# A change to a kernel

A Trainium2 kernel in raw Bass. Each change is traced through the code before it is run; then its result is given, and at the end why.

## The inputs

From the reference program:

~~~python
D_MODEL = 1024
BATCH = 1
SEQ = 512
DEPTH = 2
CHUNK = 64
N_META = 16
N_MIXERS = 2
D_FF = 4 * D_MODEL
EPS = 1e-6
M_HEADS = 8
M_DQK = D_MODEL // (2 * M_HEADS)
M_DV = D_MODEL // M_HEADS
M_QK = M_HEADS * M_DQK
M_V = M_HEADS * M_DV
M_IN = 2 * M_QK + 2 * M_V + 2 * M_HEADS
M_CHUNK = 64
A_HEADS = 8
A_DH = D_MODEL // (2 * A_HEADS)
A_DV = 2 * A_DH
Q_BLOCK = 128
SUBLN_EPS = 1e-5
N_MLSTM = (DEPTH + 1) // 2
N_DIFF = DEPTH // 2
kernel_name = "hybrid_mlstm_diffattn_stream_encoder"
_drawn_inputs = setup_inputs
def setup_inputs(seed: int = 0) -> dict:
    key = jax.random.key(seed)
    ks = jax.random.split(key, 16)
    nrm = jax.random.normal
    f32 = jnp.float32
    x = nrm(ks[0], (BATCH, SEQ, D_MODEL), f32)
    meta_tokens = nrm(ks[1], (N_META, D_MODEL), f32)
    norm_gains = 1.0 + 0.02 * nrm(ks[2], (DEPTH, 2, D_MODEL), f32)
    mlstm_w_in = nrm(ks[3], (N_MLSTM, D_MODEL, M_IN), f32) * D_MODEL ** -0.5
    ig_bias = 0.1 * nrm(ks[4], (N_MLSTM, M_HEADS), f32)
    fg_bias = jnp.linspace(3.0, 6.0, M_HEADS, dtype=f32)[None, :] + 0.1 * nrm(ks[5], (N_MLSTM, M_HEADS), f32)
    mlstm_b_gate = jnp.concatenate([ig_bias, fg_bias], axis=-1)
    mlstm_head_gain = 1.0 + 0.02 * nrm(ks[6], (N_MLSTM, M_V), f32)
    mlstm_w_out = nrm(ks[7], (N_MLSTM, M_V, D_MODEL), f32) * M_V ** -0.5
    diff_w_in = nrm(ks[8], (N_DIFF, D_MODEL, 3 * D_MODEL), f32) * D_MODEL ** -0.5
    diff_lambda = 0.1 * nrm(ks[9], (N_DIFF, 4, A_DH), f32)
    diff_head_gain = 1.0 + 0.02 * nrm(ks[10], (N_DIFF, A_HEADS * A_DV), f32)
    diff_w_out = nrm(ks[11], (N_DIFF, A_HEADS * A_DV, D_MODEL), f32) * (A_HEADS * A_DV) ** -0.5
    mlp_w_up = nrm(ks[12], (DEPTH, D_MODEL, D_FF), f32) * D_MODEL ** -0.5
    mlp_w_down = nrm(ks[13], (DEPTH, D_FF, D_MODEL), f32) * D_FF ** -0.5
    final_gain = 1.0 + 0.02 * nrm(ks[14], (D_MODEL,), f32)
    return {"x": x, "meta_tokens": meta_tokens, "norm_gains": norm_gains,
            "mlstm_w_in": mlstm_w_in, "mlstm_b_gate": mlstm_b_gate,
            "mlstm_head_gain": mlstm_head_gain, "mlstm_w_out": mlstm_w_out,
            "diff_w_in": diff_w_in, "diff_lambda": diff_lambda,
            "diff_head_gain": diff_head_gain, "diff_w_out": diff_w_out,
            "mlp_w_up": mlp_w_up, "mlp_w_down": mlp_w_down, "final_gain": final_gain}
def setup_inputs(seed=0):
    import zlib
    import numpy as np
    out = dict(_drawn_inputs(seed))
    spreads = {}
    factors = {'mlstm_head_gain': 5.08, 'diff_lambda': 8.0, 'diff_head_gain': 7.245, 'final_gain': 2.853}
    for name, (base, spread) in spreads.items():
        noise = np.random.default_rng([zlib.crc32(name.encode()), seed]).standard_normal(out[name].shape)
        drawn = base * np.exp(spread * noise) if base else spread * noise
        out[name] = __import__('jax').numpy.asarray(drawn.astype(out[name].dtype))
    for name, factor in factors.items():
        out[name] = (out[name] * factor).astype(out[name].dtype)
    return out
~~~

## The kernel

This version passes the check below. Parts that the changes do not touch are left out, as marked.

~~~python
from contextlib import ExitStack
import math
import concourse.bass as bass
from concourse import mybir
ALU = mybir.AluOpType
ACT = mybir.ActivationFunctionType
AX = mybir.AxisListType
F32 = mybir.dt.float32
F32R = mybir.dt.float32r
BF16 = mybir.dt.bfloat16
ds = bass.ds
P = 128
D = 1024
NMETA = 16
X = 512
T = NMETA + X
HALF = T // 2
CB = D // P
FF = 4096
GROUPS = FF // D
HEADS = 8
DQK = 64
GATE_COL = 3072
# ... lines 24 to 32 left out
AHEAD = 2
MISSED = [(7, 6), (14, 12)]
CAME = [(0, 0, 0), (9, 9, 8)]
U_IN0, U_OUT0, U_MLP0 = 0, 24, 32
U_IN1, U_OUT1, U_MLP1 = 96, 120, 128
U_END = 192
ALL = [(0, HALF), (HALF, HALF)]
SEQ = [(NMETA, X)]
B_SUM = 6
# ... lines 42 to 53 left out
B_Q1 = 3
TILES0 = [(0, 128), (128, 128), (256, 128), (384, 128), (512, 16)]
TILES1 = [(16, 128), (144, 128), (272, 128), (400, 128), (0, 16)]
def wait(eng, sem, value):
    if not isinstance(value, int) or value > 0:
        eng.wait_ge(sem, value)
# ... lines 60 to 68 left out
def exists(h):
    return not isinstance(h, int) or 0 <= h < HEADS
def program(nc, a, out):
    with ExitStack() as ctx:
        cursor = [(nc.sbuf_base + 63) // 64 * 64]
        limit = nc.sbuf_usable_end
        def place(name, shape, dt, where, end):
            size = 2 if dt == BF16 else 4
            for n in shape[1:]:
                size *= n
            size = (size + 31) // 32 * 32
            assert where[0] + size <= end, (name, where[0] + size - end)
            t = nc.alloc_sbuf_tensor_at(name, shape, dt, offset=where[0])
            where[0] += size
            return t
        def new(name, shape, dt=F32):
            return place(name, shape, dt, cursor, limit)
        h = new("h", [P, CB, T])
        y_at = cursor[0]
        yh = new("yh", [P, CB, T], F32R)
        yl = new("yl", [P, CB, T], F32R)
        y_end = a_at = cursor[0]
        ah = new("ah", [P, CB, T], F32R)
        al = new("al", [P, CB, T], F32R)
        a_end = cursor[0]
# ... lines 94 to 96 left out
        tbuf = new("tbuf", [P, T])
        abuf = new("abuf", [P, T])
        acc = new("acc", [P, T])
        rb = new("rb", [P, T])
        ident = new("ident", [P, P])
        ones = new("ones", [P, P])
        causal = new("causal", [P, P])
        head_mean = new("head_mean", [P, P])
        gains = new("gains", [P, 48])
        gain_rows = new("gain_rows", [48, P])
        eps_d = new("eps_d", [P, 1])
        eps_s = new("eps_s", [P, 1])
        bias_i = new("bias_i", [HEADS, 1])
        bias_f = new("bias_f", [64, 1])
        stat = new("stat", [P, 2, 8])
        lam = new("lam", [P, 8])
# ... lines 113 to 118 stand in the diff
        meta_in = place("meta_in", [NMETA, D], F32, w0, limit)
        w0 = [arena]
        qkf, vf0, nf = (place(n, [P, T], F32, w0, limit) for n in ("qkf", "vf0", "nf"))
# ... lines 122 to 127 left out
        gx, gabs, gexp, gln, glf, gone = (place(n, [64, T], F32, w0, a_end)
                                          for n in ("gx", "gabs", "gexp", "gln", "glf", "gone"))
        gi, gb, gu, gm, gnm = (place(n, [HEADS, T], F32, w0, a_end) for n in ("gi", "gb", "gu", "gm", "gnm"))
        graw = place("graw", [P, CB, 16], F32, w0, a_end)
        gwh = place("gwh", [P, CB, 40], F32R, w0, a_end)
        gwl = place("gwl", [P, CB, 40], F32R, w0, a_end)
# ... lines 134 to 136 left out
        vf1 = place("vf1", [P, T], F32, w0, limit)
# ... lines 138 to 140 left out
        vth1 = [place(f"vth1{par}", [P, 5, P], F32, w0, limit) for par in range(2)]
        att = place("att", [P, 4, X], F32, w0, limit)
        att_meta = place("att_meta", [NMETA, X], F32, w0, limit)
        attn = place("attn", [P, 4, T], F32, w0, limit)
# ... lines 145 to 151 stand in the diff
        sqf = place("sqf", [P, D], F32, w0, limit)
        ps = ctx.enter_context(nc.psum_tensor("ps", [P, 8, 512], F32))
        gate_rows = nc.dram_tensor("gate_rows", [2 * HEADS, T], F32).ap()
        def sem(name):
            return ctx.enter_context(nc.semaphore(name))
        def sems(names):
            return [sem(n) for n in names.split()]
# ... lines 159 to 168 stand in the diff
        relu_done, sqa_done, ah_done, a_ready = sems("relu_done sqa_done ah_done a_ready")
        gate_mm, gate_dve, gate_act, u_t, ucol_rd = sems("gate_mm gate_dve gate_act u_t ucol_rd")
        stack_hi, stack_lo, v_t, vth_rd, dpre, dexp, dready, emn_done = sems(
            "stack_hi stack_lo v_t vth_rd dpre dexp dready emn_done")
        s_done, p_ready, pv_done, den_done, num_rd, den_sq, x_rd, ssq_done, t_rd = sems(
# ... lines 174 to 179 stand in the diff
            "qhi_done qlo_done khi_done klo_done v_t1 vt_rd1 meta_t meta_rd")
        pv_done1, pv_rd1, ssq_done1, hln_done1, rs_rd1, z_mul1, zh_rd1 = sems(
            "pv_done1 pv_rd1 ssq_done1 hln_done1 rs_rd1 z_mul1 zh_rd1")
        sc_done = [sem(f"sc_done{c}") for c in range(2)]
        max_done = [sem(f"max_done{c}") for c in range(2)]
# ... lines 185 to 188 left out
        w_in0, w_in1 = a["mlstm_w_in"][0], a["diff_w_in"][0]
        w_out0, w_out1 = a["mlstm_w_out"][0], a["diff_w_out"][0]
        def columns(w, c0, n):
            return w.rearrange("(k p) m -> p k m", p=P)[:, :, ds(c0, n)]
        def halves(t):
            return t.rearrange("p (s n) -> p s n", s=2)
        def banks(u, spans):
            b = 2 * (u % 2)
            return ps[:, b:b + 2, 0:HALF] if len(spans) == 2 else ps[:, u % 4, 0:X]
        def tokens(t, spans):
            return halves(t) if len(spans) == 2 else t[:, NMETA:T]
# ... lines 200 to 214 stand in the diff
                sp.dma_start(raw[:, slot, :, :], src).then_inc(raw_in[slot], 16)
            def load_unit(slot, src, split):
                sp.wait_ge(split_lo, split)
                sp.dma_start(raw[:, slot // 2, :, P * (slot % 2):P * (slot % 2) + P], src).then_inc(unit_in[slot], 16)
            def load_halves(w, c0, c1):
                sp.dma_start(raw[:, 0, :, 0:DQK], columns(w, c0, DQK)).then_inc(unit_in[0], 16)
                sp.dma_start(raw[:, 0, :, DQK:P], columns(w, c1, DQK)).then_inc(half_in, 16)
            def head0(h, split):
# ... lines 223 to 228 stand in the diff
                        sp.dma_start(raw[:, j // 2, :, P * (j % 2):P * (j % 2) + P],
                                     columns(w_in0, h * P + D * j, P)).then_inc(unit_in[j], 16)
            def out_weights(w, base):
                if base == U_OUT0:
                    sp.wait_ge(split_lo, base - 2)
# ... lines 234 to 240 left out
            def mlp(layer, base):
                up = a["mlp_w_up"][layer]
                down = a["mlp_w_down"][layer].rearrange("(g k p) m -> g p k m", k=CB, p=P)
                with sp.Fori(0, GROUPS) as g:
                    for j in range(4):
                        load(j % 2, columns(up, g * D + 256 * j, 256), g * 16 + (base + 2 * j - 2))
                    for j in range(4):
                        src = down[ds(g, 1), :, :, 256 * j:256 * j + 256].rearrange("g p k m -> p (g k) m")
                        load(j % 2, src, g * 16 + (base + 8 + 2 * j - 2))
# ... lines 250 to 258 left out
            mlp(1, U_MLP1)
            for i in range(4):
                sp.wait_ge(fmul, i + 1)
                sp.dma_start(out[0, P * i:P * (i + 1), :], fin[:, i, :]).then_inc(out_sent, 16)
# ... lines 263 to 284 stand in the diff
            pool.wait_ge(gate_sent, 32)
            def step0(hd, par, pair):
# ... lines 287 to 292 left out
                pool.dma_start(nmbc[1 - par][:, :],
                               gate_rows[ds(n1 + HEADS, 1), :].broadcast_to([P, T])).then_inc(nrow_in[1 - par], 16)
                pool.wait_ge(dexp, n1 + 1)
                for c0, w in DIAG:
                    blk = dmat[1 - par][0:w, c0:c0 + w]
# ... lines 298 to 305 stand in the diff
        def _(act):
            def copy(o, i, scale=1.0):
                return nc.scalar.activation(o, i, ACT.Copy, scale=scale)
            def split(u, k, layer):
                if isinstance(u, int) and u >= U_END:
                    return
                if k % 2 == 0:
                    missed = 16 * MISSED[layer][k // 2]
                    act.wait_ge(raw_in[k // 2], (u - k) * 4 + (16 - missed))
                wait(act, unit_done, u - RING + 1)
                copy(wh[:, k, :, :], raw[:, k // 2, :, P * (k % 2):P * (k % 2) + P]).then_inc(split_hi, 1)
            def split_unit(u, j, layer, head):
                act.wait_ge(unit_in[j], head * 16 + (CAME[layer][j] + 1) * 16)
                if layer == 0 and j == 0:
                    act.wait_ge(half_in, head * 16 + 16)
                wait(act, unit_done, u - 2)
                copy(wh[:, j, :, :], raw[:, j // 2, :, P * (j % 2):P * (j % 2) + P]).then_inc(split_hi, 1)
# ... lines 323 to 348 stand in the diff
            nc.scalar.activation(gabs[fg, :], gx[fg, :], ACT.Abs).then_inc(gate_act, 1)
            act.wait_ge(gate_act, 1)
            nc.scalar.activation(gexp[fg, :], gabs[fg, :], ACT.Exp, scale=-1.0).then_inc(gate_act, 1)
            act.wait_ge(gate_act, 2)
            nc.scalar.activation(gln[fg, :], gexp[fg, :], ACT.Ln, bias=1.0).then_inc(gate_act, 1)
# ... lines 354 to 358 left out
            def step0(hd, par, pair):
                n1, nxt = hd + 1, exists(hd + 1)
                first = isinstance(hd, int) and hd < 0
# ... lines 362 to 425 left out
            def up_units(layer, base, g_all, spans, factor=None):
                t0 = spans[0][0]
# ... lines 428 to 434 left out
            def mlp(layer, base, spans):
# ... lines 436 to 445 left out
                for k in range(8):
                    if layer == 0 and k >= 8 - AHEAD:
                        split_unit(U_IN1 + k + AHEAD - 8, k + AHEAD - 8, 1, 0)
                    else:
                        split(last + 8 + k + AHEAD, (k + AHEAD) % 4, layer)
                    if layer == 0:
# ... lines 452 to 461 stand in the diff
                    wait(act, attn_rd, n - 1)
                w = NMETA + P * (i + 1)
                b = B_SC[c]
                src = ps[:, b, 0:w] if i < 3 else ps[:, b:b + 2, 0:HALF]
# ... lines 466 to 475 left out
            def keys_hi(par, c):
                k = kf1[64 * c:64 * c + 64, :]
                copy(khs[1 - par][c][0:64, :], k)
                copy(khs[1 - par][c][64:128, :], k).then_inc(khi_done, 1)
            def step1(hd, par, pair):
                n1 = hd + 1
                if exists(hd - 1):
                    turned(hd - 1, hd * 4 - 1, 3)
# ... lines 484 to 498 stand in the diff
                if exists(hd):
                    for c in range(2):
# ... lines 501 to 554 left out
        def _(dve):
            V = nc.vector
            def split(u, k):
                if isinstance(u, int) and u >= U_END:
                    return
                dve.wait_ge(split_hi, u + 1)
                V.tensor_tensor(wl[:, k, :, :], raw[:, k // 2, :, P * (k % 2):P * (k % 2) + P],
                                wh[:, k, :, :].bitcast(F32), ALU.subtract).then_inc(split_lo, 1)
            def norm_prep(n, b, spans):
                t0 = spans[0][0]
                dve.wait_ge(yh_done, 8 * n + b + 1)
                V.scalar_tensor_tensor(yl[:, b, t0:T], h[:, b, t0:T], gains[:, 8 * n + b:8 * n + b + 1],
                                       yh[:, b, t0:T].bitcast(F32), ALU.mult, ALU.subtract).then_inc(y_ready, 1)
                dve.wait_ge(sq_done, 8 * n + b + 1)
                if b == 0:
                    V.tensor_copy(acc[:, t0:T], abuf[:, t0:T]).then_inc(acc_done, 1)
                else:
                    dve.wait_ge(acc_done, 8 * n + b)
                    V.tensor_tensor(acc[:, t0:T], acc[:, t0:T], abuf[:, t0:T], ALU.add).then_inc(acc_done, 1)
            def scaled(u, k, spans, dest, src=None):
# ... lines 575 to 582 stand in the diff
            dve.wait_ge(gwh_done, 1)
# ... lines 584 to 602 stand in the diff
            V.tensor_scalar(gx[fg, :], gx[fg, :], bias_f[fg, 0:1], None, ALU.add).then_inc(gate_dve, 1)
            dve.wait_ge(gate_act, 3)
            V.scalar_tensor_tensor(glf[ig, :], gx[fg, :], 0.0, gln[fg, :], ALU.min, ALU.subtract).then_inc(gate_dve, 1)
            dve.wait_ge(gate_dve, 5)
            V.tensor_tensor_scan(gb[:, :], gone[ig, :], glf[ig, :], 0.0, ALU.mult, ALU.add).then_inc(gate_dve, 1)
            dve.wait_ge(gate_dve, 6)
            V.tensor_tensor(gu[:, :], gi[:, :], gb[:, :], ALU.subtract).then_inc(gate_dve, 1)
            dve.wait_ge(gate_dve, 7)
            V.tensor_tensor_scan(gm[:, :], gu[:, :], gu[:, :], 0.0, ALU.max, ALU.max).then_inc(gate_dve, 1)
            dve.wait_ge(gate_dve, 8)
            V.tensor_tensor(gnm[:, :], gb[:, :], gm[:, :], ALU.add).then_inc(gate_dve, 1)
            dve.wait_ge(gate_dve, 9)
# ... lines 615 to 625 left out
            def step0(hd, par, pair):
                n1, nxt = hd + 1, exists(hd + 1)
                first = isinstance(hd, int) and hd < 0
# ... lines 629 to 682 left out
            def residual(u, k, b, spans, ready=None, src=None):
                dve.wait_ge(unit_done, u + 1)
                ins = V.tensor_tensor(tokens(h[:, b, :], spans), src or banks(k, spans), tokens(h[:, b, :], spans), ALU.add)
                ins.then_inc(evac, 1)
                if ready is not None:
                    dve.wait_ge(evac, u + 1)
# ... lines 689 to 695 stand in the diff
            def up_units(base, spans, g_all, factor=None):
                t0 = spans[0][0]
                for k in range(8):
                    split(base + (k + AHEAD), (k + AHEAD) % 4)
# ... lines 700 to 712 left out
            def mlp(layer, base, spans):
                g0 = 4 * layer
                up_units(base, spans, g0, factor=2 * layer + 1)
                down_units(base + 8, spans)
                with dve.Fori(1, GROUPS - 1) as g:
                    up_units(g * 16 + base, spans, g + g0)
                    down_units(g * 16 + (base + 8), spans)
                last = base + 16 * (GROUPS - 1)
                up_units(last, spans, g0 + GROUPS - 1)
                for k in range(8):
                    split(last + 8 + k + AHEAD, (k + AHEAD) % 4)
                    residual(last + 8 + k, k, k, spans, ready=layer)
# ... lines 725 to 732 stand in the diff
            dve.wait_ge(lam_dve, 1)
            V.tensor_reduce(lam[:, 0:2], lamv[:, :, :].rearrange("p (a b) d -> p a b d", b=2)[:, :, 0, :], AX.X, ALU.add).then_inc(lam_dve, 1)
            dve.wait_ge(lam_act, 1)
# ... lines 736 to 741 stand in the diff
                    w = NMETA + P * (i + 1)
                    if i < 3:
                        V.tensor_reduce(stat[:, i % 2, c:c + 1], ps[:, B_SC[c], 0:w], AX.X, ALU.max,
# ... lines 745 to 764 left out
            def keys_lo(n1, par, c):
                dve.wait_ge(khi_done, n1 * 2 + (c + 1))
                for b in (0, 64):
                    last = V.tensor_tensor(kls[1 - par][c][b:b + 64, :], kf1[64 * c:64 * c + 64, :],
                                           khs[1 - par][c][0:64, :].bitcast(F32), ALU.subtract)
                last.then_inc(klo_done, 1)
            def step1(hd, par, pair):
                n1 = hd + 1
# ... lines 773 to 779 stand in the diff
                if exists(hd):
                    maxima(hd * 4 + 1, 1)
# ... lines 782 to 806 left out
                if exists(hd - 1):
                    dve.wait_ge(rs_rd1, hd)
# ... lines 809 to 815 stand in the diff
                    V.tensor_tensor(blk(al, hd - 1)[:, NMETA:T], zf[:, :], blk(ah, hd - 1)[:, NMETA:T].bitcast(F32),
                                    ALU.subtract).then_inc(z_ready, 1)
# ... lines 818 to 827 left out
        def _(pe):
            mm = nc.tensor.matmul
            def blocks(u, slot, mh, ml, spans, bank, free, kb0=0, kb1=CB, block_wait=None):
                if kb0 == 0:
                    pe.wait_ge(split_lo, u + 1)
                    wait(pe, evac, free)
                for kb in range(kb0, kb1):
                    if block_wait is not None:
                        block_wait(kb)
                    for n, (w, m) in enumerate(((wh, mh), (wh, ml), (wl, mh))):
                        for s, (t0, w_) in enumerate(spans):
                            last = mm(ps[:, bank + s, 0:w_], w[:, slot, kb, :], m[:, kb, t0:t0 + w_],
                                      start=(kb == 0 and n == 0), stop=(kb == CB - 1 and n == 2))
                if kb1 == CB:
                    last.then_inc(unit_done, 1)
            def unit(u, k, mh, ml, spans, block_wait=None):
                if len(spans) == 2:
# ... lines 845 to 885 stand in the diff
                    pe.wait_ge(p_ready, HEADS)
                blocks(U_OUT0 + k, k, ah, al, ALL, 2 * k, U_OUT0, kb0, kb1, z_block(0))
# ... lines 888 to 897 left out
            def step0(hd, par, pair):
                n1, nxt = hd + 1, exists(hd + 1)
                first = isinstance(hd, int) and hd < 0
                if exists(hd):
                    pe.wait_ge(stack_lo, hd + 1)
                    wait(pe, p_ready, hd)
                    if isinstance(hd, int) and hd == 0:
                        pe.wait_ge(evac, 3)
                    for j, t0, t1, b, c in PIECES:
                        s0, rows = TILES0[j]
                        for m, q in enumerate((qhs[par], qls[par])):
# ... lines 909 to 925 stand in the diff
                    pe.wait_ge(num_rd, hd + 1)
                    weighted(par, None, den_done)
                if nxt:
# ... lines 929 to 946 left out
                if nxt:
                    pe.wait_ge(evac, n1 * 3 + 2)
                    wait(pe, t_rd, n1)
                    for s, (t0, w) in enumerate(TILES0):
# ... lines 951 to 965 stand in the diff
                    for k in range(8):
                        unit(u0 + k, k, yh, yl, spans, y_block(2 * layer + 1) if first and k == 0 else None)
                        if first and k == 0:
                            mean_squares(2 * layer + 1, spans)
                    for k in range(8):
                        unit(u0 + (8 + k), k, ah, al, spans,
                             (lambda kb: pe.wait_ge(a_ready, g * 8 + (kb + 1))) if k == 0 else None)
                group(base, g0, True)
                with pe.Fori(1, GROUPS) as g:
                    group(g * 16 + base, g + g0)
# ... lines 976 to 985 stand in the diff
                for c in range(2):
                    wait(pe, exp_done[c], n)
# ... lines 988 to 1015 left out
            def squares(n):
                pe.wait_ge(pv_rd1, n + 1)
                mm(ps[:, B_PV1, :], head_mean[:, :], abuf[:, NMETA:T], start=True, stop=True).then_inc(ssq_done1, 1)
            def out_part(k, kb0, kb1):
                if kb0 == 0 and k == 2:
                    pe.wait_ge(exp_done[0], 4 * HEADS)
                blocks(U_OUT1 + k, k, ah, al, SEQ, k, U_OUT1, kb0, kb1, z_block(1))
            def step1(hd, par, pair):
                n1, nxt = hd + 1, exists(hd + 1)
                last_head = isinstance(hd, int) and hd == HEADS - 1
# ... lines 1026 to 1031 stand in the diff
                if exists(hd - 1):
                    turn(hd * 4 - 1, 3)
                if nxt:
# ... lines 1035 to 1063 left out
                if exists(hd):
# ... lines 1065 to 1067 left out
                        out_part(0, 5, 6)
                        out_part(1, 0, 1)
                    wait(pe, meta_rd, hd)
# ... lines 1071 to 1094 stand in the diff
                elif last_head:
                    out_part(1, 5, 6)
            heads_loop(pe, 1, step1)
# ... lines 1098 to 1129 left out
~~~

## The check

Each version is built for the chip and then run in the instruction-level simulator with its race detector on. The run must end, and the outputs must be finite and agree with the reference within bounds. A version can fail by a data race, a semaphore race, a deadlock, NaN or inf, wrong values, a read of memory that it has not written, or a refusal by the build. The simulator fills memory that was never written with NaN and refuses most reads of bytes that still belong to an earlier tile. The race detector takes semaphore waits and drains, with what follows from them, as order. Queue order serves between TensorE's matmuls and transposes, except in the row-tile case below; on another engine it does not order a compute instruction's write after an earlier compute instruction's read, whatever the distance. It also counts as data races, when nothing orders them, two engines on one PSUM bank and 32-partition quadrant, reads included; two matmuls from different row tiles of one tiling mode into one bank and quadrant; and two Pool instructions in which different Q7 cores both read or both write the same 16 partitions, the cores being counted from each operand's start partition. A wait on an engine's compute instruction covers its earlier compute instructions. Most reads of SBUF or PSUM bytes last written under another tensor's name are refused, padding included.

## Change 1, to the kernel above

~~~diff
--- before.py
+++ after.py
@@ -113,6 +113,7 @@
         ucol = new("ucol", [P, 5, HEADS])
         neg_row = new("neg_row", [1, P], BF16)
         one_row = new("one_row", [1, 64], BF16)
+        lamv = new("lamv", [P, 4, DQK])
         arena = cursor[0]
         w0 = [arena]
         xin = place("xin", [P, 4, D], F32, w0, limit)
@@ -145,7 +146,6 @@
         es = [[place("e00", [P, T], F32, w0, limit), place("e01", [P, T], F32, w0, limit)],
               [tbuf, place("e11", [P, T], F32, w0, limit)]]
         zf = place("zf", [P, X], F32, w0, limit)
-        lamv = place("lamv", [P, 4, DQK], F32, [a_at], a_end)
         w0 = [arena]
         fin = place("fin", [P, 4, D], F32, w0, limit)
         gfin = place("gfin", [P, D], F32, w0, limit)
@@ -159,10 +159,10 @@
         raw_in = [sem(f"raw_in{i}") for i in range(RAW)]
         mrow_in = [sem(f"mrow_in{i}") for i in range(2)]
         nrow_in = [sem(f"nrow_in{i}") for i in range(2)]
-        x_in, small_in, lamv_in, gfin_in, gate_sent, out_sent = sems("x_in small_in lamv_in gfin_in gate_sent out_sent")
-        consts, ident_made, gain_t, gain_rd, gw_zero, gwh_done, gw_ready = sems(
-            "consts ident_made gain_t gain_rd gw_zero gwh_done gw_ready")
-        x_t, hx_rd, hm_rd = sems("x_t hx_rd hm_rd")
+        small_in, gains_in, meta_come, lamv_in, gfin_in, gate_sent, out_sent = sems("small_in gains_in meta_come lamv_in gfin_in gate_sent out_sent")
+        ones_made, consts, ident_made, gain_t, gain_rd, gw_zero, gwh_done, gw_ready = sems(
+            "ones_made consts ident_made gain_t gain_rd gw_zero gwh_done gw_ready")
+        x_t, hx_rd, meta_t0, hm_rd = sems("x_t hx_rd meta_t0 hm_rd")
         split_hi, split_lo, unit_done, evac = sems("split_hi split_lo unit_done evac")
         h_ready, yh_done, y_ready, sq_done, acc_done, sum_done, ln_done, rb_ready = sems(
             "h_ready yh_done y_ready sq_done acc_done sum_done ln_done rb_ready")
@@ -174,6 +174,7 @@
             "s_done p_ready pv_done den_done num_rd den_sq x_rd ssq_done t_rd")
         lsig, w_done, hln_done, e_done, rs_rd, z_mul, zh_rd, z_ready = sems(
             "lsig w_done hln_done e_done rs_rd z_mul zh_rd z_ready")
+        x_in = [sem(f"x_in{i}") for i in range(4)]
         unit_in = [sem(f"unit_in{i}") for i in range(3)]
         half_in = sem("half_in")
         qhi_done, qlo_done, khi_done, klo_done, v_t1, vt_rd1, meta_t, meta_rd = sems(
@@ -200,15 +201,15 @@
         block = ctx.enter_context(nc.Block())
         @block.sync
         def _(sp):
-            sp.dma_start(xin[:, :, :], a["x"][0].rearrange("(i p) d -> p i d", p=P)).then_inc(x_in, 16)
-            sp.dma_start(meta_in[:, :], a["meta_tokens"]).then_inc(x_in, 16)
-            sp.dma_start(gain_rows[0:32, :], a["norm_gains"].rearrange("l n (c p) -> (l n c) p", p=P)).then_inc(small_in, 16)
-            sp.dma_start(gain_rows[32:40, :], a["mlstm_head_gain"].rearrange("l (c p) -> (l c) p", p=P)).then_inc(small_in, 16)
-            sp.dma_start(gain_rows[40:48, :], a["diff_head_gain"].rearrange("l (c p) -> (l c) p", p=P)).then_inc(small_in, 16)
+            def load_x(j):
+                sp.dma_start(xin[:, :, 256 * j:256 * j + 256],
+                             a["x"][0].rearrange("(i p) d -> p i d", p=P)[:, :, 256 * j:256 * j + 256]).then_inc(x_in[j], 16)
+            load_x(0)
+            sp.dma_start(graw[:, :, :], columns(w_in0, GATE_COL, 16)).then_inc(small_in, 16)
             bg = a["mlstm_b_gate"].rearrange("l (g o) -> (l g) o", o=1)
             sp.dma_start(bias_i[:, :], bg[0:HEADS, :]).then_inc(small_in, 16)
             sp.dma_start(bias_f[FG_ROW:FG_ROW + HEADS, :], bg[HEADS:2 * HEADS, :]).then_inc(small_in, 16)
-            sp.dma_start(graw[:, :, :], columns(w_in0, GATE_COL, 16)).then_inc(small_in, 16)
+            load_x(1)
             def load(slot, src, split=None):
                 if split is not None:
                     sp.wait_ge(split_lo, split)
@@ -223,6 +224,8 @@
                 for j in range(3):
                     if split is not None:
                         sp.wait_ge(split_lo, split + j)
+                    elif j > 0:
+                        load_x(j + 1)
                     if j == 0:
                         load_halves(w_in0, h * DQK, h * DQK + D // 2)
                     else:
@@ -263,22 +266,28 @@
             sp.wait_ge(out_sent, 4 * 16)
         @block.gpsimd
         def _(pool):
-            nc.gpsimd.memset(ones[:, :], 1.0).then_inc(consts, 1)
-            nc.gpsimd.memset(head_mean[:, :], 1.0 / P).then_inc(consts, 1)
+            nc.gpsimd.memset(ones[:, :], 1.0).then_inc(ones_made, 1)
+            pool.wait_ge(ones_made, 1)
+            nc.gpsimd.affine_select(out=ident[:, :], in_=ones[:, :], compare_op=ALU.is_equal, fill=0.0, base=0,
+                                    pattern=[[-1, P]], channel_multiplier=1).then_inc(ident_made, 1)
+            nc.gpsimd.memset(gwh[:, :, :].bitcast(F32), 0.0).then_inc(gw_zero, 1)
+            nc.gpsimd.memset(gwl[:, :, :].bitcast(F32), 0.0).then_inc(gw_zero, 1)
             nc.gpsimd.memset(eps_d[:, :], EPS).then_inc(consts, 1)
             nc.gpsimd.memset(eps_s[:, :], SUBLN_EPS).then_inc(consts, 1)
+            nc.gpsimd.memset(head_mean[:, :], 1.0 / P).then_inc(consts, 1)
             nc.gpsimd.memset(one_row[:, :], 1.0).then_inc(consts, 1)
             nc.gpsimd.memset(neg_row[:, 0:64], NEG).then_inc(consts, 1)
             nc.gpsimd.memset(neg_row[:, 64:P], 0.0).then_inc(consts, 1)
+            nc.gpsimd.affine_select(out=causal[:, :], in_=ones[:, :], compare_op=ALU.is_ge, fill=0.0, base=0,
+                                    pattern=[[1, P]], channel_multiplier=-1).then_inc(consts, 1)
+            for c in range(1, CB):
+                pool.wait_ge(sq_done, c + 1)
+                wait(pool, acc_done, c if c > 1 else 0)
+                nc.gpsimd.tensor_tensor(acc[:, :], abuf[:, :] if c == 1 else acc[:, :], (abuf, tbuf)[c % 2][:, :],
+                                        ALU.add).then_inc(acc_done, 2 if c == 1 else 1)
             nc.gpsimd.memset(gone[:, :], 1.0).then_inc(consts, 1)
-            nc.gpsimd.memset(gwh[:, :, :].bitcast(F32), 0.0).then_inc(gw_zero, 1)
-            nc.gpsimd.memset(gwl[:, :, :].bitcast(F32), 0.0).then_inc(gw_zero, 1)
+            pool.dma_start(lamv[:, :, :], a["diff_lambda"][0:1].broadcast_to([P, 4, DQK])).then_inc(lamv_in, 16)
             pool.wait_ge(consts, 8)
-            nc.gpsimd.affine_select(out=ident[:, :], in_=ones[:, :], compare_op=ALU.is_equal, fill=0.0, base=0,
-                                    pattern=[[-1, P]], channel_multiplier=1).then_inc(ident_made, 1)
-            nc.gpsimd.affine_select(out=causal[:, :], in_=ones[:, :], compare_op=ALU.is_ge, fill=0.0, base=0,
-                                    pattern=[[1, P]], channel_multiplier=-1).then_inc(ident_made, 1)
-            pool.wait_ge(ident_made, 2)
             pool.wait_ge(gate_dve, 10)
             pool.dma_start(gate_rows[0:HEADS, :], gm[:, :]).then_inc(gate_sent, 16)
             pool.dma_start(gate_rows[HEADS:2 * HEADS, :], gnm[:, :]).then_inc(gate_sent, 16)
@@ -298,8 +307,6 @@
                     last = nc.gpsimd.tensor_tensor(blk, blk, causal[0:w, 0:w], ALU.mult)
                 last.then_inc(dready, 1)
             heads_loop(pool, 1, step0, tail=0)
-            pool.wait_ge(unit_done, U_IN1)
-            pool.dma_start(lamv[:, :, :], a["diff_lambda"][0:1].broadcast_to([P, 4, DQK])).then_inc(lamv_in, 16)
             pool.wait_ge(z_ready, 2 * HEADS)
             pool.dma_start(gfin[:, :], a["final_gain"].rearrange("(o d) -> o d", o=1).broadcast_to([P, D])).then_inc(gfin_in, 16)
         @block.scalar
@@ -323,26 +330,30 @@
             def norm_prep(n, b, spans):
                 t0 = spans[0][0]
                 copy(yh[:, b, t0:T], h[:, b, t0:T], gains[:, 8 * n + b:8 * n + b + 1]).then_inc(yh_done, 1)
-                wait(act, acc_done, 8 * n + b)
-                nc.scalar.activation(abuf[:, t0:T], h[:, b, t0:T], ACT.Square).then_inc(sq_done, 1)
-            def norm_factor(n, spans):
+                wait(act, acc_done, 8 * n + b if n > 0 else b - 1)
+                sq = tbuf if n == 0 and b % 2 else abuf
+                nc.scalar.activation(sq[:, t0:T], h[:, b, t0:T], ACT.Square).then_inc(sq_done, 1)
+            def norm_factor(n, spans, bank=B_SUM):
                 act.wait_ge(sum_done, n + 1)
-                src = ps[:, B_SUM:B_SUM + 2, 0:HALF] if len(spans) == 2 else ps[:, B_SUM, 0:X]
+                src = ps[:, bank:bank + 2, 0:HALF] if len(spans) == 2 else ps[:, bank, 0:X]
                 nc.scalar.activation(tokens(rb[:, :], spans), src, ACT.Ln, bias=eps_d[:, 0:1], scale=1.0 / D).then_inc(ln_done, 1)
                 act.wait_ge(ln_done, n + 1)
                 nc.scalar.activation(tokens(rb[:, :], spans), tokens(rb[:, :], spans), ACT.Exp, scale=-0.5).then_inc(rb_ready, 1)
             nc.scalar.preload_act_table_set("natural_log_exp_and_others")
-            for u in range(AHEAD):
-                split_unit(u, u, 0, 0)
+            act.dma_start(gain_rows[0:32, :], a["norm_gains"].rearrange("l n (c p) -> (l n c) p", p=P)).then_inc(gains_in, 16)
+            act.dma_start(gain_rows[32:40, :], a["mlstm_head_gain"].rearrange("l (c p) -> (l c) p", p=P)).then_inc(gains_in, 16)
+            act.dma_start(gain_rows[40:48, :], a["diff_head_gain"].rearrange("l (c p) -> (l c) p", p=P)).then_inc(gains_in, 16)
+            act.dma_start(meta_in[:, :], a["meta_tokens"]).then_inc(meta_come, 16)
+            act.wait_ge(meta_t0, 1)
+            copy(h[:, :, 0:NMETA], ps[:, 7, 0:P].rearrange("p (c t) -> p c t", t=NMETA)).then_inc(hm_rd, 1)
+            act.wait_ge(hm_rd, 1)
+            act.wait_ge(gain_rd, 1)
             for c in range(CB):
-                act.wait_ge(x_t, c + 1)
-                copy(h[:, c, 0:NMETA], ps[:, 4 + c % 2, 0:NMETA]).then_inc(hm_rd, 1)
-                if c == 0:
-                    act.wait_ge(gain_rd, 1)
-                act.wait_ge(hm_rd, c + 1)
                 act.wait_ge(hx_rd, c + 1)
                 norm_prep(0, c, ALL)
-            norm_factor(0, ALL)
+                if c in (1, 3):
+                    split_unit(c // 2, c // 2, 0, 0)
+            norm_factor(0, ALL, 4)
             split_unit(2, 2, 0, 0)
             fg = slice(FG_ROW, FG_ROW + HEADS)
             act.wait_ge(gate_dve, 4)
@@ -452,10 +463,11 @@
                         act.wait_ge(h_ready, base_h(2) + k + 1)
                         norm_prep(2, k, ALL)
             out_product(0, U_OUT0, 1, ALL)
-            mlp(0, U_MLP0, ALL)
-            norm_factor(2, ALL)
             act.wait_ge(lam_dve, 2)
             nc.scalar.activation(lam[:, 2:4], lam[:, 0:2], ACT.Exp).then_inc(lam_act, 1)
+            mlp(0, U_MLP0, ALL)
+            split_unit(U_IN1 + 2, 2, 1, 0)
+            norm_factor(2, ALL)
             def scores(n, i, c):
                 act.wait_ge(max_done[c], n + 1)
                 if c == 0:
@@ -484,15 +496,15 @@
                 if exists(hd):
                     scores(hd * 4, 0, 0)
                     scores(hd * 4, 0, 1)
-                if exists(n1):
-                    split_unit(n1 * 3 + (U_IN1 + 2), 2, 1, n1)
-                elif exists(hd):
-                    act.wait_ge(unit_done, U_OUT1)
-                    split(U_OUT1 + 2, 2, 1)
                 if exists(hd):
                     act.wait_ge(v_t1, hd + 1)
                     copy(vth1[par][:, 0:4, :], ps[:, B_TR1, :].rearrange("p (s e) -> p s e", e=P))
                     copy(vth1[par][0:16, 4, :], ps[0:16, B_TR1 + 1, 0:P]).then_inc(vt_rd1, 1)
+                    if exists(n1):
+                        split_unit(n1 * 3 + (U_IN1 + 2), 2, 1, n1)
+                    else:
+                        act.wait_ge(unit_done, U_OUT1)
+                        split(U_OUT1 + 2, 2, 1)
                 if exists(hd - 1):
                     act.wait_ge(meta_t, hd)
                     copy(att_meta[:, :], ps[0:NMETA, B_TR1, :]).then_inc(meta_rd, 1)
@@ -575,8 +587,13 @@
                 dve.wait_ge(unit_done, u + 1)
                 V.tensor_tensor(tokens(dest, spans), src or banks(k, spans), tokens(rb[:, :], spans), ALU.mult).then_inc(evac, 1)
             dve.wait_ge(gain_t, 1)
-            V.tensor_copy(gains[:, :], ps[:, 7, 0:48]).then_inc(gain_rd, 1)
-            dve.wait_ge(small_in, 6 * 16)
+            V.tensor_copy(gains[:, :], ps[:, 6, 0:48]).then_inc(gain_rd, 1)
+            def x_out(c):
+                dve.wait_ge(x_t, c + 1)
+                V.tensor_copy(h[:, c, NMETA:T], ps[:, 4 + c % 2, :]).then_inc(hx_rd, 1)
+            x_out(0)
+            x_out(1)
+            dve.wait_ge(small_in, 3 * 16)
             dve.wait_ge(gw_zero, 2)
             V.tensor_copy(gwh[:, :, 0:HEADS], graw[:, :, 0:HEADS])
             V.tensor_copy(gwh[:, :, FG_ROW:FG_ROW + HEADS], graw[:, :, HEADS:2 * HEADS]).then_inc(gwh_done, 1)
@@ -584,19 +601,20 @@
             V.tensor_tensor(gwl[:, :, 0:HEADS], graw[:, :, 0:HEADS], gwh[:, :, 0:HEADS].bitcast(F32), ALU.subtract)
             V.tensor_tensor(gwl[:, :, FG_ROW:FG_ROW + HEADS], graw[:, :, HEADS:2 * HEADS],
                             gwh[:, :, FG_ROW:FG_ROW + HEADS].bitcast(F32), ALU.subtract).then_inc(gw_ready, 1)
-            for u in range(AHEAD):
-                split(u, u)
             for c in range(CB):
-                dve.wait_ge(x_t, c + 1)
-                V.tensor_copy(h[:, c, NMETA:T], ps[:, c % 4, :]).then_inc(hx_rd, 1)
-                dve.wait_ge(hx_rd, c + 1)
-                norm_prep(0, c, ALL)
+                dve.wait_ge(yh_done, c + 1)
+                V.scalar_tensor_tensor(yl[:, c, :], h[:, c, :], gains[:, c:c + 1], yh[:, c, :].bitcast(F32),
+                                       ALU.mult, ALU.subtract).then_inc(y_ready, 1)
+                if c + 2 < CB:
+                    x_out(c + 2)
+                if c in (1, 3):
+                    split(c // 2, c // 2)
             ig, fg = slice(0, HEADS), slice(FG_ROW, FG_ROW + HEADS)
             split(2, 2)
             dve.wait_ge(rb_ready, 1)
             dve.wait_ge(gate_mm, 1)
-            V.tensor_tensor(halves(gi[:, :]), ps[ig, 4:6, 0:HALF], halves(rb[ig, :]), ALU.mult).then_inc(gate_dve, 1)
-            V.tensor_tensor(halves(gx[fg, :]), ps[fg, 4:6, 0:HALF], halves(rb[fg, :]), ALU.mult).then_inc(gate_dve, 1)
+            V.tensor_tensor(halves(gi[:, :]), ps[ig, 6:8, 0:HALF], halves(rb[ig, :]), ALU.mult).then_inc(gate_dve, 1)
+            V.tensor_tensor(halves(gx[fg, :]), ps[fg, 6:8, 0:HALF], halves(rb[fg, :]), ALU.mult).then_inc(gate_dve, 1)
             dve.wait_ge(gate_dve, 1)
             V.tensor_scalar(gi[:, :], gi[:, :], bias_i[:, 0:1], None, ALU.add).then_inc(gate_dve, 1)
             dve.wait_ge(gate_dve, 2)
@@ -689,7 +707,7 @@
                     V.nop().then_inc(h_ready, 1)
             def out_product(base, n, spans):
                 for k in range(8):
-                    residual(base + k, k, k, spans, ready=n, src=ps[:, 4:6, 0:HALF] if n == 1 and k == 2 else None)
+                    residual(base + k, k, k, spans, ready=n, src=ps[:, 2 * (k % 4):2 * (k % 4) + 2, 0:HALF] if n == 1 else None)
                     if k < 6:
                         split(base + k + 4, k % 4)
                     norm_prep(n, k, spans)
@@ -725,8 +743,6 @@
                     if layer == 0:
                         norm_prep(2, k, ALL)
             out_product(U_OUT0, 1, ALL)
-            mlp(0, U_MLP0, ALL)
-            dve.wait_ge(rb_ready, 3)
             dve.wait_ge(lamv_in, 16)
             V.tensor_tensor(lamv[:, 0, :], lamv[:, 0, :], lamv[:, 1, :], ALU.mult)
             V.tensor_tensor(lamv[:, 2, :], lamv[:, 2, :], lamv[:, 3, :], ALU.mult).then_inc(lam_dve, 1)
@@ -736,6 +752,9 @@
             V.scalar_tensor_tensor(lam[:, 4:5], lam[:, 3:4], -LAMBDA_INIT, lam[:, 2:3], ALU.add, ALU.subtract).then_inc(lam_dve, 1)
             V.tensor_scalar(gains[:, 40:48], gains[:, 40:48], 1.0 - LAMBDA_INIT, None, ALU.mult).then_inc(lam_dve, 1)
             dve.wait_ge(lam_dve, 4)
+            mlp(0, U_MLP0, ALL)
+            split(U_IN1 + 2, 2)
+            dve.wait_ge(rb_ready, 3)
             def maxima(n, i):
                 for c in range(2):
                     dve.wait_ge(sc_done[c], n + 1)
@@ -773,7 +792,7 @@
                 if exists(hd):
                     maxima(hd * 4, 0)
                     weights(hd, hd * 4, 0)
-                if exists(n1):
+                if exists(n1) and exists(hd):
                     split(n1 * 3 + (U_IN1 + 2), 2)
                 elif exists(hd):
                     split(U_OUT1 + 2, 2)
@@ -809,7 +828,8 @@
                     V.tensor_tensor(zf[:, :], zf[:, :], acc[:, NMETA:T], ALU.mult).then_inc(z_mul1, 1)
                 if exists(n1):
                     wait(dve, v_t1, n1)
-                    scaled(n1 * 3 + (U_IN1 + 2), 0, ALL, vf1[:, :])
+                    scaled(n1 * 3 + (U_IN1 + 2), 0, ALL, vf1[:, :],
+                           ps[:, 4:6, 0:HALF] if isinstance(hd, int) and hd < 0 else None)
                     split(n1 * 3 + (U_IN1 + 4), 1)
                 if exists(hd - 1):
                     dve.wait_ge(zh_rd1, hd)
@@ -845,41 +865,19 @@
                     blocks(u, k % 4, mh, ml, spans, 2 * (k % 2), u - 1, block_wait=block_wait)
                 else:
                     blocks(u, k % 4, mh, ml, spans, k % 4, u - 3, block_wait=block_wait)
-            def mean_squares(n, spans):
+            def mean_squares(n, spans, bank=B_SUM):
                 pe.wait_ge(acc_done, 8 * n + 8)
                 for s, (t0, w) in enumerate(spans):
-                    last = mm(ps[:, B_SUM + s, 0:w], ones[:, :], acc[:, t0:t0 + w], start=True, stop=True)
+                    last = mm(ps[:, bank + s, 0:w], ones[:, :], acc[:, t0:t0 + w], start=True, stop=True)
                 last.then_inc(sum_done, 1)
             def y_block(n):
                 return lambda kb: pe.wait_ge(y_ready, 8 * n + kb + 1)
-            pe.wait_ge(ident_made, 1)
-            pe.wait_ge(small_in, 6 * 16)
-            nc.tensor.transpose(ps[:, 7, 0:48], gain_rows[:, :], ident[0:48, 0:48]).then_inc(gain_t, 1)
-            pe.wait_ge(x_in, 2 * 16)
-            for c in range(CB):
-                wait(pe, hx_rd, c - 3)
-                wait(pe, hm_rd, c - 1)
-                for i in range(4):
-                    nc.tensor.transpose(ps[:, c % 4, P * i:P * (i + 1)], xin[:, i, P * c:P * (c + 1)], ident[:, :])
-                nc.tensor.transpose(ps[:, 4 + c % 2, 0:NMETA], meta_in[:, P * c:P * (c + 1)],
-                                    ident[0:NMETA, 0:NMETA]).then_inc(x_t, 1)
-            pe.wait_ge(gw_ready, 1)
-            pe.wait_ge(hm_rd, CB)
-            for kb in range(CB):
-                pe.wait_ge(y_ready, kb + 1)
-                for n, (w, m) in enumerate(((gwh, yh), (gwh, yl), (gwl, yh))):
-                    for s, (t0, w_) in enumerate(ALL):
-                        last = mm(ps[0:40, 4 + s, 0:w_], w[:, kb, :], m[:, kb, t0:t0 + w_],
-                                  start=(kb == 0 and n == 0), stop=(kb == CB - 1 and n == 2))
-            last.then_inc(gate_mm, 1)
-            pe.wait_ge(gain_rd, 1)
-            mean_squares(0, ALL)
             def z_block(layer):
                 return lambda kb: pe.wait_ge(z_ready, HEADS * layer + kb + 1)
             def part0(n1, j, kb0, kb1):
                 first = isinstance(n1, int) and n1 == 0
                 if first and j == 2:
-                    pe.wait_ge(gate_dve, 2)
+                    pe.wait_ge(ln_done, 1)
                 blocks(n1 * 3 + j, j, yh, yl, ALL, 2 * j if first else 0, 0 if first else n1 * 3 + j, kb0, kb1)
             def out_part0(k, kb0, kb1):
                 if kb0 == 0 and k > 0:
@@ -909,17 +907,17 @@
                             last = mm(ps[0:rows, b, c:c + t1 - t0], ks[par][:, s0:s0 + rows], q[:, t0:t1],
                                       start=(m == 0), stop=(m == 1))
                     last.then_inc(s_done, 1)
-                if nxt:
+                if nxt and not first:
                     part0(n1, 0, 0, CB)
-                else:
+                elif not nxt:
                     out_part0(0, 0, 4)
                 if exists(hd):
                     pe.wait_ge(p_ready, hd + 1)
                     pe.wait_ge(vth_rd, hd + 1)
                     weighted(par, vth0[par], pv_done)
-                if nxt:
+                if nxt and not first:
                     part0(n1, 1, 0, CB)
-                else:
+                elif not nxt:
                     out_part0(0, 4, 6)
                     out_part0(1, 0, 3)
                 if exists(hd):
@@ -951,15 +949,50 @@
                         o = ps[:, B_ND, P * s:P * (s + 1)] if w == P else ps[0:w, B_ND + 1, 0:P]
                         last = nc.tensor.transpose(o, vf0[:, t0:t0 + w], ident[:, :])
                     last.then_inc(v_t, 1)
-            pe.wait_ge(hx_rd, CB)
+            def turn_x(c):
+                pe.wait_ge(x_in[c // 2], 16)
+                wait(pe, hx_rd, c - 1)
+                for i in range(4):
+                    last = nc.tensor.transpose(ps[:, 4 + c % 2, P * i:P * (i + 1)], xin[:, i, P * c:P * (c + 1)], ident[:, :])
+                last.then_inc(x_t, 1)
+            pe.wait_ge(ident_made, 1)
+            pe.wait_ge(gains_in, 3 * 16)
+            nc.tensor.transpose(ps[:, 6, 0:48], gain_rows[:, :], ident[0:48, 0:48]).then_inc(gain_t, 1)
+            pe.wait_ge(meta_come, 16)
+            for c in range(CB):
+                last = nc.tensor.transpose(ps[:, 7, NMETA * c:NMETA * (c + 1)], meta_in[:, P * c:P * (c + 1)],
+                                           ident[0:NMETA, 0:NMETA])
+            last.then_inc(meta_t0, 1)
+            turn_x(0)
+            turn_x(1)
+            pe.wait_ge(gw_ready, 1)
+            pe.wait_ge(gain_rd, 1)
+            pe.wait_ge(hm_rd, 1)
+            for kb in range(CB):
+                if kb + 2 < CB:
+                    turn_x(kb + 2)
+                pe.wait_ge(y_ready, kb + 1)
+                for n, (w, m) in enumerate(((gwh, yh), (gwh, yl), (gwl, yh))):
+                    for s, (t0, w_) in enumerate(ALL):
+                        last = mm(ps[0:40, 6 + s, 0:w_], w[:, kb, :], m[:, kb, t0:t0 + w_],
+                                  start=(kb == 0 and n == 0), stop=(kb == CB - 1 and n == 2))
+                if kb == CB - 1:
+                    last.then_inc(gate_mm, 1)
+                part0(0, 0, kb, kb + 1)
+                if kb >= 3:
+                    part0(0, 1, kb - 3, kb - 2)
+            part0(0, 1, 5, 6)
+            mean_squares(0, ALL, 4)
+            part0(0, 1, 6, CB)
             heads_loop(pe, 1, step0, tail=0)
             for k in range(2):
                 out_part0(k, 6, 7)
             out_part0(2, 0, 7)
             for k in range(3):
                 out_part0(k, 7, CB)
+            pe.wait_ge(t_rd, HEADS)
             for k in range(3, 8):
-                unit(U_OUT0 + k, k, ah, al, ALL)
+                blocks(U_OUT0 + k, k % 4, ah, al, ALL, 2 * (k % 4), U_OUT0 + k - 3)
             def mlp(layer, base, spans):
                 g0 = 4 * layer
                 def group(u0, g, first=False):
@@ -976,10 +1009,11 @@
             mlp(0, U_MLP0, ALL)
             def part(n1, j, kb0, kb1, block_wait=None):
                 free = n1 * 3 + (U_IN1 + (-2, 0, 2)[j])
-                if isinstance(n1, int):
-                    free = max(free, U_IN1)
-                blocks(n1 * 3 + (U_IN1 + j), j, yh, yl, SEQ if j == 0 else ALL, B_Q1 if j == 0 else 0,
-                       free, kb0, kb1, block_wait)
+                first = isinstance(n1, int) and n1 == 0
+                if first:
+                    free = U_IN1
+                blocks(n1 * 3 + (U_IN1 + j), j, yh, yl, SEQ if j == 0 else ALL,
+                       B_Q1 if j == 0 else 4 if first and j == 2 else 0, free, kb0, kb1, block_wait)
             def scores(n, i, par):
                 w = NMETA + P * (i + 1)
                 cuts = [(0, w)] if i < 3 else ALL
@@ -1026,6 +1060,8 @@
                 if exists(hd):
                     pe.wait_ge(qlo_done, n1)
                     pe.wait_ge(klo_done, n1 * 2)
+                    if isinstance(hd, int) and hd == 0:
+                        pe.wait_ge(evac, U_IN1 + 3)
                     scores(hd * 4, 0, par)
                 if not exists(hd) and exists(hd - 1):
                     out_part(2, 0, 6)
@@ -1071,24 +1107,26 @@
                     wait(pe, vt_rd1, hd + 1)
                     turn(hd * 4, 0)
                 if nxt:
-                    part(n1, 1, 0, 3)
+                    part(n1, 1, 0, 2)
                 elif last_head:
                     out_part(1, 1, 3)
                 if exists(hd):
                     scores(hd * 4 + 2, 2, par)
                     turn(hd * 4 + 1, 1)
                 if nxt:
-                    part(n1, 1, 3, CB)
+                    part(n1, 1, 2, CB)
                 elif last_head:
                     out_part(1, 3, 5)
                 if exists(hd - 1):
                     if not exists(hd):
                         out_part(3, 3, 6)
-                    squares(hd - 1)
                 if exists(hd):
                     if nxt:
                         pe.wait_ge(evac, n1 * 3 + (U_IN1 + 1))
                     scores(hd * 4 + 3, 3, par)
+                if exists(hd - 1):
+                    squares(hd - 1)
+                if exists(hd):
                     turn(hd * 4 + 2, 2)
                 if nxt:
                     part(n1, 2, 0, CB)
~~~

### Trace

1. The hunks in order.
- Allocation: `lamv` becomes its own [P, 4, DQK] F32 buffer (1024 bytes per partition) and leaves the `a_at` alias.
- Semaphores: `x_in` becomes four; `gains_in`, `meta_come`, `ones_made` and `meta_t0` are new.
- SP: `xin` is loaded in four column slices. The gain and meta loads move to the Act queue. `load_x(2)` and `load_x(3)` go into `head0`.
- Pool: `ident` comes earlier, `causal` increments `consts`, seven adds into `acc` are new, the `gone` memset moves behind them, and the `lamv` DMA moves early.
- Act: squares alternate `abuf`/`tbuf`, one copy fills the meta columns of `h`, splits 0 and 1 move to c = 1 and c = 3, and norm 0 uses bank 4.
- Act, layer 1: the lambda exp, split U_IN1+2 and `split_unit` move.
- DVE: gains are read from bank 6, `x_out` is new, splits 0 and 1 move into the c loop, and gates are read from banks 6 and 7.
- DVE, later: `out_product` source banks, the lambda work, split U_IN1+2 and the first `vf1` bank change.
- PE: `turn_x` is new and uses banks 4 and 5. Gate matmuls go to banks 6 and 7, interleaved with `part0(0, 0, ...)` and `part0(0, 1, ...)`. Units U_OUT0+3 onward use banks 2*(k%4). The `part`, `scores` and `squares` positions change.

2. Do the `acc_done` numbers work with two square buffers? Pool c=1 waits `sq_done` 2, adds `abuf` and `tbuf`, and raises `acc_done` 0 to 2. c=2 waits `sq_done` 3 and `acc_done` 2, giving 3. c=7 gives 8.
Act b=2 rewrites `abuf` after `acc_done` 1, which only the jump to 2 meets. b=3 rewrites `tbuf` after 2. b=4 needs the c=2 add and waits 3. b=7 waits 6, so the c=5 read of `tbuf` is over. The count closes at 8, as `mean_squares(0, ...)` expects.

3. Are the Pool operands legal? `tensor_tensor` on `acc`, `abuf` and `tbuf` is SBUF only and starts at partition 0 on each operand, so every core keeps its own 16 partitions. Its read of its own `acc` output has the `acc_done` wait. `ident` reads `ones` after `ones_made` 1. `causal` also comes after that wait.

4. Is `eps_d` ordered before Act's Ln? Act waits `sum_done` 1, PE waits `acc_done` 8, and the memset of `eps_d` precedes those Pool adds. That covers `eps_d`, `eps_s`, `head_mean`, `one_row` and `neg_row`.

5. Is `gone` ordered before its read? The memset now stands after the c=7 add and raises only `consts`. The reader is `V.tensor_tensor_scan(gb[:, :], gone[ig, :], ...)`, after `dve.wait_ge(gate_dve, 5)`.
The DVE waits ahead of it are `gain_t`, `x_t`, `small_in`, `gw_zero`, `gwh_done`, `yh_done`, `split_hi`, `rb_ready`, `gate_mm`, `gate_dve` and `gate_act`. The newest Pool instruction among their causes is the c=7 add, through `acc_done` 8, `sum_done` and `rb_ready`. The removed `ident_made` position behind `consts` 8 used to cover `gone`. This is an unordered write and read, provided the run gets that far.

6. Does the opening start on PE? The gain transpose waits `ident_made` 1 and `gains_in` 48. The eight meta transposes fill bank 7 columns 0 to 127 and raise `meta_t0`. `turn_x(0)` writes bank 4 and `turn_x(1)` bank 5, so `x_t` = 2.
DVE copies gains, runs `x_out(0)` (`x_t` 1) and `x_out(1)` (`x_t` 2), then makes `gwh` and `gwl`. `small_in` gets three DMAs before it is needed (`graw`, `bias_i`, `bias_f`), which matches 3 * 16. PE passes `gw_ready`, `gain_rd` and `hm_rd`.

7. PE loop, kb=0. `turn_x(2)` waits `x_in[1]` 16 and `hx_rd` 1, which is met, so `x_t` becomes 3. `y_ready` 1 comes from DVE's c=0 after `yh_done` 1. The gate matmuls run. Then comes `part0(0, 0, 0, 1)`, which is `blocks(0, 0, yh, yl, ALL, 0, 0, 0, 1)`. With `kb0 == 0` it executes `pe.wait_ge(split_lo, u + 1)`, that is `split_lo` >= 1. The next transpose, `turn_x(3)`, stands in trip kb=1, behind this wait in the PE stream.

8. Who raises `split_lo` to 1? Only DVE's `split` increments it in the printed lines, and the pre-loop `for u in range(AHEAD): split(u, u)` is removed.
- DVE c=0: waits `yh_done` 1, writes `yl` block 0, then `x_out(2)` waits `x_t` 3, met by `turn_x(2)`. No split is issued.
- DVE c=1: waits `yh_done` 2, writes `yl` block 1, then `if c + 2 < CB: x_out(c + 2)` runs `x_out(3)`, whose wait is `x_t` >= 4. Only after it stands `split(0, 0)`.

9. Can `x_t` reach 4 otherwise? Its increments are the `turn_x` calls only, one each: 0, 1 and 2 have run, and `turn_x(3)` is behind the `split_lo` wait. PE holds at `split_lo` 1 for DVE, and DVE holds at `x_t` 4 for PE. Act cannot break it: it goes through c=1 and `split_unit(0, 0, 0, 0)`, raising `split_hi` to 1, then stops at `hx_rd` 4, which DVE would raise in the same blocked `x_out(3)`. Waits sit in each engine's program order, so no later instruction can overtake them. The cycle is independent of timing and DMA arrival.

10. Does anything fail earlier? Banks 4 and 5 alternate under `hx_rd` waits: `turn_x(2)` rewrites bank 4 after copy 0. Bank 6 (gains) is reused after `gain_rd` and bank 7 after `hm_rd`. Act's write of h columns 0 to 15 and DVE's write from column 16 are disjoint. DVE's `yl` reads follow `yh_done`, which covers Act's meta copy. The growth for `lamv` is 1 KiB; the total cannot be formed from the printed lines.

11. Weighing: the cycle between PE's `split_lo` 1 in trip kb=0 and DVE's `x_t` 4 in trip c=1 is certain and comes before any gate work. The `gone` race of step 5 needs the scan, and Pool itself stalls before that memset, so it is never reached. The forecast is a deadlock near the start of the run.

Verdict before the run: it deadlocks (chance of passing: 2 in 100).

### Result

The version deadlocked.

~~~text
DeadlockException: Deadlock detected!
simulate(): machine quiescent with 41 timeline(s) still parked — deadlock:
  core 0 I-1944: parked on SemWait { wait: SyncWait { sync_type: semaphore, id: 121, ant_name: Some("x_t"), wait_mode: sem_ge_imm, wait_value: Some(4), wait_reg: None }, receive_overhead_ns: 7 }
  core 0 I-3748: parked on SemWait { wait: SyncWait { sync_type: semaphore, id: 126, ant_name: Some("split_lo"), wait_mode: sem_ge_imm, wait_value: Some(1), wait_reg: None }, receive_overhead_ns: 29 }
[cut]
~~~

## Trying a fix

Steps 7 to 9 found it: the `x_t` 4 wait is DVE's, in `x_out(3)`; the `split_lo` 1 wait is PE's, in `part0(0, 0, 0, 1)`. `split(0, 0)` must precede `x_out(3)`. Step 5's unordered `gone` memset would show next, so it must precede the Pool adds.

~~~diff
--- before.py
+++ after.py
@@ -281,4 +281,5 @@
             nc.gpsimd.affine_select(out=causal[:, :], in_=ones[:, :], compare_op=ALU.is_ge, fill=0.0, base=0,
                                     pattern=[[1, P]], channel_multiplier=-1).then_inc(consts, 1)
+            nc.gpsimd.memset(gone[:, :], 1.0).then_inc(consts, 1)
             for c in range(1, CB):
                 pool.wait_ge(sq_done, c + 1)
@@ -286,5 +287,4 @@
                 nc.gpsimd.tensor_tensor(acc[:, :], abuf[:, :] if c == 1 else acc[:, :], (abuf, tbuf)[c % 2][:, :],
                                         ALU.add).then_inc(acc_done, 2 if c == 1 else 1)
-            nc.gpsimd.memset(gone[:, :], 1.0).then_inc(consts, 1)
             pool.dma_start(lamv[:, :, :], a["diff_lambda"][0:1].broadcast_to([P, 4, DQK])).then_inc(lamv_in, 16)
             pool.wait_ge(consts, 8)
@@ -606,8 +606,8 @@
                 V.scalar_tensor_tensor(yl[:, c, :], h[:, c, :], gains[:, c:c + 1], yh[:, c, :].bitcast(F32),
                                        ALU.mult, ALU.subtract).then_inc(y_ready, 1)
+                if c in (1, 3):
+                    split(c // 2, c // 2)
                 if c + 2 < CB:
                     x_out(c + 2)
-                if c in (1, 3):
-                    split(c // 2, c // 2)
             ig, fg = slice(0, HEADS), slice(FG_ROW, FG_ROW + HEADS)
             split(2, 2)
~~~

Act raises `split_hi` to 1 after its c=1 preparation, needing only `hx_rd` 2, so DVE's split frees PE for `turn_x(3)`. `split(1, 1)` needs only `hx_rd` 4, already raised in c=1. `consts` still totals 8, and `acc_done` 8 now covers `gone` through `rb_ready`. The remaining risk is a hidden fault in the layer 1 reordering, where many lines are left out. Chance of passing: 82 in 100.

The patched version passed the check.

The patched version passed; it was not run on a chip. That confirms the new split order, but no run tested the `gone` move alone, so that race stays a reading. It was not the sole place: a DVE wait for `consts` 8 before the scan would serve. Nor must `split(0, 0)` precede `x_out(3)`: `turn_x(3)` issued ahead of PE's `split_lo` 1 wait would break that cycle too. "needing only `hx_rd` 2" and "needs only `hx_rd` 4" are false: `split_unit` also waits `unit_in[j]` 16, and for j = 0 `half_in` 16; Act's c = 3 preparation, ahead of the second split, also waits `acc_done` 2, which Pool's first add raises. Both changes cure; the `gone` memset gives up its later place.

## Why change 1 failed

The deciding rule, from the code and the message, is that an engine's waits hold its stream in order. Before the change DVE ran `split(0, 0)` and `split(1, 1)` ahead of its `h` copies, and PE ran every x transpose before its first unit, so these two waits could not close a cycle.

A chip would hang too: the Trainium skill's page on debugging hangs lists unsatisfiable semaphore waits as a cause.

The trace in hindsight. Steps 7 to 9 decided it, and they hold. Step 11 is wrong that the cycle comes before any gate work: `gwh` and `gwl` are made and the gate matmuls of kb = 0 are issued before it, as steps 6 and 7 have it. The gate work behind `gate_mm` is not reached.

Step 5 named a second fault, the `gone` memset unordered with the scan. The failing run stopped before it: `sq_done` reaches 3, and Pool's c = 3 add waits for 4. In the earlier kernel the memset also stood before the two `gw_zero` memsets, so `dve.wait_ge(gw_zero, 2)` covered it. In the patched version it stands before the adds, and `acc_done` 8 covers it through `sum_done` and `rb_ready`. The race itself was never run. The pass of the patched version also answers what was left open: the later layers pass the check, and the space total of step 10 fits.

To carry over. When the order of work in two engines' streams changes, write both instruction streams side by side, loops trip by trip, and check that no wait stands ahead of the increment the other engine needs before it can answer, here `split_lo` 1 against `x_t` 4.
